# A change to a kernel

A Trainium2 kernel in raw Bass for eight cores. Each change is traced through the code before it is run; then its result is given, and at the end why.

## The inputs

From the reference program:

~~~python
D_MODEL = 1024
BATCH = 32
SEQ = 256
DEPTH = 1
DEC_BATCH = 4
DEC_SEQ = 1024
GRID_W = 64
CHUNK = 128
N_RET_HEADS = 4
RET_DK = D_MODEL // 8
RET_DV = D_MODEL // 4
RET_QK = N_RET_HEADS * RET_DK
RET_V = N_RET_HEADS * RET_DV
N_SG_GROUPS = 4
SG_WIDTH = D_MODEL
SG_GROUP = SG_WIDTH // N_SG_GROUPS
D_FF = ((8 * D_MODEL // 3 + 127) // 128) * 128
N_MOD = 9
ROPE_THETA = 10000.0
EPS = 1e-6
IN_SIZES = (RET_QK, RET_QK, RET_V, RET_V, SG_WIDTH, SG_WIDTH, 2 * D_MODEL)
IN_WIDTH = sum(IN_SIZES)
IN_SPLITS = tuple(int(s) for s in np.cumsum(IN_SIZES)[:-1])
def setup_inputs(seed: int = 0) -> dict:
    key = jax.random.key(seed)
    ks = jax.random.split(key, 24)
    nrm = lambda k, s, sc=1.0: jax.random.normal(k, s, jnp.float32) * sc
    D = D_MODEL
    base_logit = jnp.log(2.0 ** (5.0 + jnp.arange(N_RET_HEADS, dtype=jnp.float32)) - 1.0)
    return {
        "x_prompt": nrm(ks[0], (BATCH, SEQ, D)),
        "x_sample": nrm(ks[1], (DEC_BATCH, DEC_SEQ, D)),
        "state_ret_fwd": nrm(ks[2], (DEC_BATCH, DEPTH, N_RET_HEADS, RET_DK, RET_DV), 0.3),
        "state_ret_bwd": nrm(ks[3], (DEC_BATCH, DEPTH, N_RET_HEADS, RET_DK, RET_DV), 0.3),
        "c": nrm(ks[4], (DEC_BATCH, D)),
        "c_ctx": nrm(ks[5], (D,)),
        "w_ada": nrm(ks[6], (DEPTH, D, N_MOD * D), 0.3 * D ** -0.5),
        "b_ada": nrm(ks[7], (DEPTH, N_MOD * D), 0.1),
        "g_norm": 1.0 + nrm(ks[8], (DEPTH, 6, D), 0.1),
        "w_ffn1_in": nrm(ks[9], (DEPTH, D, 2 * D_FF), D ** -0.5),
        "w_ffn1_out": nrm(ks[10], (DEPTH, D_FF, D), D_FF ** -0.5),
        "w_in": nrm(ks[11], (DEPTH, D, IN_WIDTH), D ** -0.5),
        "ret_decay_logit": base_logit[None, None, :] + nrm(ks[12], (DEPTH, 2, N_RET_HEADS), 0.1),
        "g_ret": 1.0 + nrm(ks[13], (DEPTH, RET_V), 0.1),
        "w_ret_br": nrm(ks[14], (DEPTH, RET_V, D), RET_V ** -0.5),
        "g_sg": 1.0 + nrm(ks[15], (DEPTH, SG_WIDTH), 0.1),
        "b_sg": nrm(ks[16], (DEPTH, SG_WIDTH), 0.02),
        "w_sp": nrm(ks[17], (DEPTH, N_SG_GROUPS, CHUNK, CHUNK), CHUNK ** -0.5),
        "b_sp": 1.0 + nrm(ks[18], (DEPTH, N_SG_GROUPS, CHUNK), 0.1),
        "w_sg_br": nrm(ks[19], (DEPTH, SG_WIDTH, D), SG_WIDTH ** -0.5),
        "w_out": nrm(ks[20], (DEPTH, D, D), D ** -0.5),
        "w_ffn2_in": nrm(ks[21], (DEPTH, D, 2 * D_FF), D ** -0.5),
        "w_ffn2_out": nrm(ks[22], (DEPTH, D_FF, D), D_FF ** -0.5),
    }
~~~

## The kernel

This version passes the check below. Parts that the changes do not touch are left out, as marked.

~~~python
import numpy as np
from contextlib import ExitStack
import concourse.bass as bass
import concourse.mybir as mybir
from concourse.bass_utils import run_bass_kernel_spmd
F32 = mybir.dt.float32
BF16 = mybir.dt.bfloat16
AF = mybir.ActivationFunctionType
ALU = mybir.AluOpType
D = 1024
DFF = 2816
NTOK = 1536
EPS = 1e-6
NSLOT = 12
NJ = 22
# ... lines 16 to 21 left out
def slot_index():
    names = [("ada", r, q) for r in range(9) for q in range(4)]
    for L in (0, 2):
        names += [("w1", L, j) for j in range(NJ)]
        names += [("w2", L, s) for s in range(NJ // 2)]
    names += [("k", s) for s in range(2)] + [("q", s) for s in range(2)]
    for nm in ("v", "g", "vs"):
# ... lines 29 to 32 left out
    return {name: i for i, name in enumerate(names)}
class Marks:
# ... lines 35 to 41 left out
    def up(self, sem, *names, step=1):
        self.count[sem] = self.count.get(sem, 0) + step
        for name in names:
            self.value[name] = (sem, self.count[sem])
        return self.sems.get(sem), step
    def need(self, eng, *names):
        out = []
        for name in names:
            if name in self.value:
                sem, v = self.value[name]
                if v > self.passed.get((eng, sem), 0):
                    self.passed[(eng, sem)] = v
                    out.append((self.sems.get(sem), v))
        return out
# ... lines 56 to 58 left out
class Ring:
# ... lines 60 to 63 left out
    def restart(self):
        self.i = 0
        self.frees = {}
    def take(self, group, *frees):
        b = self.i % self.n
        self.i += 1
        before = self.frees.get(b, ())
        self.frees[b] = frees
        self.place[group] = b
        return b, before
    def take2(self, group, *frees):
# ... lines 75 to 77 left out
        before = self.frees.get(b, ()) + self.frees.get(b + 1, ())
        self.frees[b] = self.frees[b + 1] = frees
        self.place[group] = b
        return b, before
    def give(self, b, n, group, *frees):
        before = ()
        for i in range(b, b + n):
            before += self.frees.get(i, ())
            self.frees[i] = frees
# ... lines 87 to 100 left out
def chunks(G):
    return range(0, 8) if G == 0 else range(8, 12)
def tiles(G):
    return (0, 1) if G == 0 else (2,)
def order(on):
    on("setup")
    for c in range(4):
        on("sq", 0, c)
    on("ada0")
    on("pre", 0, 0)
    for c in range(4):
        on("pre", 0, c + 1)
        on("T", 0, c)
# ... lines 114 to 134 stand in the diff
            on("sq", 1, c - 2)
            on("pre", 1, c - 2)
        on("post", 0, c)
        if 3 <= c < 8:
            on("T", 1, c - 3)
    on("y3", 0, 0)
    on("T", 1, 5)
    on("sq", 1, 7)
    on("pre", 1, 7)
    on("y3", 0, 1)
    on("T", 1, 6)
    on("sq", 1, 8)
    on("pre", 1, 8)
    on("y3", 0, 2)
    on("post", 0, 9)
    on("T", 1, 7)
    on("y3", 0, 3)
    on("post", 0, 10)
    on("y3", 0, 4)
    on("K", 0, 7)
    on("post", 0, 11)
    on("sq", 1, 9)
    on("pre", 1, 9)
    on("T", 1, 8)
    on("K", 0, 6)
    on("UB", 7)
    on("sq", 1, 10)
    on("pre", 1, 10)
    on("T", 1, 9)
    on("K", 0, 5)
    on("UB", 6)
    on("sq", 1, 11)
    on("pre", 1, 11)
    on("T", 1, 10)
    on("K", 0, 4)
    on("UB", 5)
    on("T", 1, 11)
    for c in range(3, -1, -1):
        on("K", 0, c)
        on("UB", c + 1)
# ... lines 175 to 180 stand in the diff
            if first <= i - 2 <= last:
# ... lines 182 to 187 stand in the diff
                on("qd", G, i - 1)
            if first <= i - 3:
                on("rgT", G, i - 3)
            if first <= i - 2 <= last:
                on("norm", G, i - 2)
            if first <= i - 1 <= last:
                on("sc", G, i - 1)
            if i <= last:
                on("qa", G, i)
            if first <= i - 1 <= last:
# ... lines 198 to 209 stand in the diff
            on("sp", G, e, t)
        for e in range(8):
            for t in tiles(G):
                on("gates", G, e, t)
        if G == 0:
            for c in range(8):
                on("W", 0, c)
                if c >= 2:
                    on("sq", 2, c - 2)
                    on("pre", 2, c - 2)
                on("post", 1, c)
                if c >= 3:
                    on("T", 2, c - 3)
                if c % 2:
                    on("K", 1, 11 - c // 2)
                    if c > 1:
                        on("UB", 12 - c // 2)
            for c in (6, 7):
                on("sq", 2, c)
                on("pre", 2, c)
                on("T", 2, c - 1)
            on("UB", 8)
            on("T", 2, 7)
    for j in range(7):
        if j < 4:
            on("W", 1, 8 + j)
        if 2 <= j < 6:
            on("sq", 2, 6 + j)
            on("pre", 2, 6 + j)
        if j < 4:
            on("post", 1, 8 + j)
        on("hid", 2, j, 0)
        if j >= 3:
            on("T", 2, 5 + j)
        on("hid", 2, j, 1)
    for j in range(7):
        on("hid", 2, j, 2)
    for j in range(7, NJ):
        for t in range(3):
            on("hid", 2, j, t)
    for c in range(12):
        on("y", 2, c)
        on("post", 2, c)
    on("end")
def build_program():
# ... lines 255 to 258 left out
    x_in = dram("x_in", [NTOK, D])
# ... lines 260 to 264 left out
    s0_d = dram("s0", [2, 128, 1024])
# ... lines 266 to 268 left out
    st_out = dram("st_out", [3, 2, 2, 128, 1024], kind="ExternalOutput")
# ... lines 270 to 272 left out
    with es:
        def sb(name, shape, dt=F32):
            return es.enter_context(nc.sbuf_tensor("sb_" + name, shape, dt))
        U = sb("U", [128, 35840], BF16)
        Wt = [sb(f"W{i}", [128, 2048], BF16) for i in range(NSLOT)]
        hT = sb("hT", [128, 8, NTOK], BF16)
        xb = sb("xb", [128, 4, 1024])
        RA = sb("RA", [128, 1024])
        RB = sb("RB", [128, 1024])
        RG = sb("RG", [128, 1024])
        t1 = sb("t1", [128, 1024])
        xn = sb("xn", [128, 2, 1024], BF16)
        junk = sb("junk", [128, 1024], BF16)
        tmp3 = sb("tmp3", [128, 3, 512])
        SS = [sb("Sa", [128, 1024]), sb("Sb", [128, 1024])]
        Sfbf = sb("Sfbf", [128, 1024], BF16)
        MT = sb("MT", [128, 512])
        C = sb("C", [128, 8, 128])
        qdec = sb("qdec", [128, 2, 512], BF16)
        wspT = sb("wspT", [128, 4, 128], BF16)
        identB = sb("identB", [128, 128], BF16)
        cT32 = sb("cT32", [128, 8, 32], BF16)
# ... lines 295 to 303 left out
        xst = U[:, 11264:35840].bitcast(F32).rearrange("p (c d) -> p c d", d=1024)
        setf = U[:, 0:11264].bitcast(F32)
        small = setf[:, 0:NS]
        lgt = setf[:, 688:696]
        lg = setf[:, 696:704]
        karg = setf[:, 704:712]
        earg = setf[:, 720:1232]
        qe = setf[:, 1232:2256].rearrange("p (a e) -> p a e", e=512)
        bsp_b = setf[:, 2256:2768]
        wsp_n = U[:, 5536:6048].rearrange("p (g j) -> p g j", j=128)
# ... lines 314 to 321 stand in the diff
            return U[:, o:o + 1024]
        def Sb_(c):
            o = 8192 + c * 1024 if c < 8 else 20480 + (c - 8) * 1024
            return U[:, o:o + 1024]
        def k_(c):
            o = 24576 + (c if c < 8 else c - 8) * 512
            return U[:, o:o + 512]
# ... lines 329 to 335 left out
        rg = U[:, 30720:31744]
        kw = [U[:, 31744:32256], U[:, 32256:32768]]
        r_t = xn[:].rearrange("p a d -> p (a d)").bitcast(F32)
        sgl_ = [sgl, xb[:, 3, :]]
# ... lines 340 to 360 left out
        def ct_b(c_):
            if c_ == 7:
                return 0
            if c_ == 11:
                return 2
            return (1 if c_ < 8 else 2) if c_ % 2 else 0
# ... lines 367 to 372 left out
        def before_b(c_):
            return ("ld_s0b",) if c_ == 7 else ("Sf", 7) if c_ == 11 else ("Sb", c_ + 1)
        def before_f(c_):
            return ("ld_s0f",) if c_ == 0 else ("Sb", 8) if c_ == 8 else ("Sf", c_ - 1)
        def n_b(c_):
            return 7 - c_ if c_ < 8 else 27 - c_
# ... lines 379 to 391 stand in the diff
        slots = Slots()
        def pe_prog(pe):
            held = []
            def W(name):
                return Wt[slots.at(name) % NSLOT]
            def mm(out, lhsT, rhs, start, stop, *names):
# ... lines 398 to 400 left out
            def feat(group, b, before, wname, c0, rhs, ready, last, *names):
                for k in range(8):
# ... lines 403 to 405 left out
                    done = [slots.free(wname)] if last and k == 7 else []
                    mm(ps[:, b, :], w[:, k * 256 + c0:k * 256 + c0 + 128], rhs(k), k == 0, k == 7, *([group, *names] if k == 7 else []), *done)
            def toks(group, b, before, wname, cidx, last, inform):
                t_ = slice(cidx * 128, (cidx + 1) * 128)
                for k in range(8):
# ... lines 411 to 414 left out
                    names = [slots.free(nm)] if last and k % 4 == 3 else []
# ... lines 416 to 418 left out
            def toks2(group, wname, cidx, last, *frees, at=None):
                b, before = banks.take2(group, *frees) if at is None else banks.give(at, 2, group, *frees)
                for half in range(2):
                    toks(group, b + half, before, wname + (half,), cidx, last, half == 1)
            def setup():
# ... lines 424 to 428 left out
                for nm, row in (("RG", RG), ("RA", RA), ("RB", RB)):
                    b, before = banks.take2((nm + "_ps",), (nm + "0",))
                    for half in range(2):
                        for w in m.need("pe", ("ld_mod0",), ("onesf",), *before):
                            pe.wait_ge(*w)
                        mm(ps[:, b + half, :], onesf, row[0:1, half * 512:(half + 1) * 512], True, True, *([(nm + "_ps",)] if half else []))
                b, before = banks.take(("rs_ps",), ("C",))
# ... lines 436 to 438 left out
            def ada0():
                for r in (1, 0):
                    b, before = banks.take2(("mod_ps", r), ("mod_read", r))
                    for q in range(4):
                        nm = ("ada", r, q)
# ... lines 444 to 449 left out
            def ada(r):
                b, before = banks.take(("ada_ps", r), ("adar", r))
                for k in range(8):
                    for q in range(4):
                        nm = ("ada", r, q)
                        w = W(nm)
                        for x in m.need("pe", *before, ("w", nm), ("cT32",)):
# ... lines 457 to 460 left out
                        mm(ps[32 * q:32 * q + 32, b, 0:256], cT32[:, k, :], w[:, k * 256:(k + 1) * 256], k == 0, k == 7, *names)
            def T(L, cidx):
# ... lines 463 to 465 left out
                src = xn[:, (L * 12 + cidx) % 2, :]
                for k in range(8):
                    for w in m.need("pe", *before, ("xn", L, cidx), ("identB",)):
# ... lines 469 to 471 left out
            def hid(L, j, t):
# ... lines 473 to 476 left out
                b, before = banks.take(("b_ps", L, j, t), ("hid", L, j, t))
                feat(("b_ps", L, j, t), b, before, ("w1", L, j), 128, rhs, ready, t == 2)
            def y_mm(L, cidx, kk, half, b, before, last):
                nm = ("w2", L, kk // 2)
                w = W(nm)
                for x in m.need("pe", *before, ("w", nm), ("hid", L, 21, cidx // 4)):
                    pe.wait_ge(*x)
                names = [slots.free(nm)] if last and kk % 2 and half else []
                if kk == NJ - 1 and half:
                    names.append(("y_ps", L, cidx))
                o = (kk % 2) * 1024 + half * 512
                mm(ps[:, b + half, :], hidden[:, kk, cidx * 128:(cidx + 1) * 128], w[:, o:o + 512], kk == 0, kk == NJ - 1, *names)
            def y(L, cidx):
                b, before = banks.take2(("y_ps", L, cidx), ("y_read", L, cidx))
                for kk in range(NJ):
                    for half in range(2):
                        y_mm(L, cidx, kk, half, b, before, cidx == 11)
            def y3(L, part):
                if part == 0:
                    held[:] = [banks.take2(("y_ps", L, 9 + i), ("y_read", L, 9 + i)) for i in range(3)]
                for kk in range(8 * part, 8 * part + 8) if part < 2 else range(16, NJ):
                    for i in range(3) if part < 2 else (part - 2,):
                        for half in range(2):
                            y_mm(L, 9 + i, kk, half, *held[i], i == 2)
            def K(G, cidx):
                last = cidx == chunks(G)[0]
                group = ("k_ps", cidx)
                b, before = banks.give(banks.at(("T_ps", 1, 6)), 1, group, ("k_read", 7)) if cidx == 7 else banks.take(group, ("k_read", cidx))
                toks(("k_ps", cidx), b, before, ("k", G), cidx, last, True)
                toks2(("v_ps", cidx), ("v", G), cidx, last, ("v", cidx))
# ... lines 507 to 511 left out
            def UB(cidx):
                outer(("ub_ps", cidx), cidx, ("kbw", cidx), *banks.take2(("ub_ps", cidx), ("Sb", cidx)))
            def q(G, cidx):
                b, before = banks.give(7, 1, ("q_ps", cidx), ("q_read", cidx))
                toks(("q_ps", cidx), b, before, ("q", G), cidx, cidx == chunks(G)[-1], True)
# ... lines 517 to 536 left out
            def o(G, cidx):
                b, before = banks.give(0, 2, ("o_ps", cidx), ("normed", cidx))
                for h in range(4):
# ... lines 540 to 545 left out
                    for w in m.need("pe", ("qTd", cidx, 0), ("Sfbf", cidx)):
                        pe.wait_ge(*w)
                    mm(out, qTd[0][:, hs], Sfbf[:, ev], False, False)
                    for w in m.need("pe", ("qTd", cidx, 1), ("Sbbf", cidx)):
                        pe.wait_ge(*w)
                    mm(out, qTd[1][:, hs], Sb_(cidx)[:, ev], False, True, *([("o_ps", cidx)] if h == 3 else []))
            def rgT(G, cidx):
                b, before = banks.give(7, 1, ("rgT_ps", cidx), ("rgT", cidx))
                out = ps[:, b, :].bitcast(BF16)
                for e in range(8):
                    for w in m.need("pe", *before, ("rg", cidx)):
                        pe.wait_ge(*w)
                    ins = pe.transpose(out=out[:, e * 128:(e + 1) * 128], in_=rg[:, e * 128:(e + 1) * 128], identity=identB[:])
                ins.then_inc(*m.up("pe_sum", ("rgT_ps", cidx)))
            def vs(G, cidx):
                toks2(("vs_ps", cidx), ("vs", G), cidx, cidx == chunks(G)[-1], ("gvs", cidx), at={0: 2, 1: 4, 8: 2, 9: 4}.get(cidx))
            def u(G, e, t):
                last = t == tiles(G)[-1]
                b, before = banks.take(("u_ps", e, t), ("u", e, t))
                feat(("u_ps", e, t), b, before, ("u", G, e // 2), (e % 2) * 128, lambda k: hT[:, k, t * 512:(t + 1) * 512], [("hT", 1, 4 * t + 3)], last and e % 2 == 1)
            def sp(G, e, t):
                b, before = banks.take(("sp_ps", e, t), ("sp_read", e, t))
                for i, cidx in enumerate(range(4 * t, 4 * t + 4)):
                    for w in m.need("pe", *before, ("vn", cidx), ("wspT",)):
                        pe.wait_ge(*w)
                    mm(ps[:, b, i * 128:(i + 1) * 128], vn_(cidx)[:, e * 128:(e + 1) * 128], wspT[:, e // 2, :], True, True, *([("sp_ps", e, t)] if i == 3 else []))
            def gates(G, e, t):
                last = t == tiles(G)[-1]
# ... lines 574 to 578 left out
                feat(("gs_ps", e, t), b, before, ("gt", G, e), 128, hx, [], last)
# ... lines 580 to 582 left out
                feat(("sg_ps", e, t), b, before, ("br", G, e), 128, lambda k: su_[G][:, k, gt], [("su", 7, t)], last)
            def Wo(G, cidx):
                last = cidx == chunks(G)[-1]
                b, before = banks.take2(("y_ps", 1, cidx), ("y_read", 1, cidx))
                for kk in range(8):
                    nm = ("wo", G, kk // 2)
                    for half in range(2):
# ... lines 590 to 592 left out
                        names = [slots.free(nm)] if last and kk % 2 and half else []
# ... lines 594 to 597 left out
            steps = {"setup": setup, "ada0": ada0, "ada": ada, "T": T, "hid": hid, "y": y, "y3": y3, "K": K, "UB": UB, "q": q, "g": g, "kq": kq, "uf": uf, "sc": sc, "o": o, "rgT": rgT, "vs": vs, "u": u, "sp": sp, "gates": gates, "W": Wo}
            def on(name, *args):
                slots.stage += 1
                if name in steps:
                    steps[name](*args)
            slots.stage = 0
            order(on)
        def act_prog(a):
            junk_by = [("wspT",)]
            def setup():
# ... lines 608 to 611 left out
                a.activation(out=cT32[:].rearrange("p k (r s) -> p k r s", s=2), in_=c2.unsqueeze(2).to_broadcast([128, 8, 16, 2]), func=AF.Silu).then_inc(*m.up("act_tile", ("cT32",)))
# ... lines 613 to 615 left out
                for nm, row in (("RG", RG), ("RB", RB)):
                    for w in m.need("act", (nm + "_ps",)):
                        a.wait_ge(*w)
                    a.activation(out=two(row[:]), in_=pair(banks.at((nm + "_ps",))), func=AF.Copy).then_inc(*m.up("act_tile", (nm + "0",)))
# ... lines 620 to 637 left out
            def sq(L, cidx):
                n = L * 12 + cidx
                x = xst[:, cidx, :] if L == 0 else xb[:, (n - 12) % 4, :]
                for w in m.need("act", ("ld_xst", cidx) if L == 0 else ("x", L - 1, cidx), junk_by[0]):
# ... lines 642 to 644 left out
            def T(L, cidx):
                t = cidx // 4
                frees = [("b_ps", 0, 21, t)] if L == 1 else [("gs_ps", 7, t)] if L == 2 else []
                for w in m.need("act", ("T_ps", L, cidx), *frees):
# ... lines 649 to 651 left out
            def post(L, cidx):
# ... lines 653 to 658 left out
            def hid(L, j, t):
                i, before = tring.take(("gate", L, j, t), ("hid", L, j, t))
# ... lines 661 to 663 left out
            def K(G, cidx):
                frees = [("y_ps", 0, 11)] if G == 0 else [("ret_ps", 7, 1)]
                for w in m.need("act", ("v_ps", cidx), *frees):
                    a.wait_ge(*w)
                a.activation(out=two(v_(cidx)), in_=pair(banks.at(("v_ps", cidx))), func=AF.Copy).then_inc(*m.up("act_tile", ("v", cidx)))
            def store(n):
                done, where = (("Sb", 7 - n), (0, 1)) if n < 8 else (("Sf", n - 8), (0, 0)) if n < 16 else (("Sb", 27 - n), (0, 1)) if n < 20 else (("Sf", n - 12), (0, 0))
# ... lines 671 to 677 stand in the diff
                    store(n - 1)
                for w in m.need("act", before_b(cidx), ("cc",), ("y_ps", 0, 11) if cidx < 8 else ("ret_ps", 7, 1)):
                    a.wait_ge(*w)
                a.activation(out=Sb_(cidx), in_=S_in(n), func=AF.Identity, scale=cc[:, ct:ct + 1]).then_inc(*m.up("act_tile", ("Sbbf", cidx)))
            def kq(G, cidx):
                for w in m.need("act", ("kq_ps", cidx), *([("sc_ps", cidx - 1), ("qTd", cidx - 1, 1)] if cidx else [("y_ps", 0, 11)])):
                    a.wait_ge(*w)
                a.activation(out=kqT, in_=ps[:, banks.at(("kq_ps", cidx)), :].bitcast(BF16), func=AF.Copy).then_inc(*m.up("act_tile", ("kqT", cidx)))
            def uf(G, cidx):
# ... lines 687 to 689 left out
                frees = [("o_ps", cidx - 1)] if cidx else []
                for w in m.need("act", before_f(cidx), *frees):
                    a.wait_ge(*w)
                a.activation(out=Sfbf[:], in_=S_in(n), func=AF.Identity, scale=cc[:, ct:ct + 1]).then_inc(*m.up("act_tile", ("Sfbf", cidx)))
            def norm(G, cidx):
                b = banks.at(("o_ps", cidx))
                for h in range(4):
                    oo = ps[:, b + h // 2, (h % 2) * 256:(h % 2) * 256 + 256]
                    for w in m.need("act", ("onorm", cidx), ("rg", cidx - 1) if cidx % 8 else ("T_ps", 2, 7) if cidx else ("T_ps", 1, 11)):
# ... lines 699 to 706 left out
            def g(G, cidx):
                free = {0: ("y_ps", 0, 11), 1: ("st_x", 11), 8: ("vn", 6), 9: ("st_x", 19)}.get(cidx, ("rg", cidx - 2))
                for w in m.need("act", ("g_ps", cidx), free, ("xn", 1, 11) if G == 0 else ("xn", 2, 7)):
                    a.wait_ge(*w)
                a.activation(out=two(sgl_[cidx % 2]), in_=pair(banks.at(("g_ps", cidx))), func=AF.Silu).then_inc(*m.up("act_tile", ("sgl", cidx)))
            def vs(G, cidx):
                first, last = chunks(G)[0], chunks(G)[-1]
                if cidx == first + 1:
                    store(n_f(last))
                free = ("vn", cidx - 2) if cidx - 2 >= first else ("rg", last - 1 + cidx % 2)
# ... lines 717 to 730 left out
            steps = {"setup": setup, "sq": sq, "T": T, "post": post, "hid": hid, "K": K, "UB": UB, "rgT": rgT, "kq": kq, "uf": uf, "norm": norm, "g": g, "vs": vs, "u": u, "gates": gates}
            order(lambda name, *x: steps[name](*x) if name in steps else None)
        def dve_prog(v):
            t1_by = [("C",)]
            def setup():
# ... lines 736 to 744 left out
                v.scalar_tensor_tensor(out=two(RA[:]), in0=pair(banks.at(("RA_ps",))), scalar=1.0, in1=two(RG[:]), op0=ALU.add, op1=ALU.mult).then_inc(*m.up("dve_tile", ("RA0",)))
# ... lines 746 to 771 left out
                v.tensor_tensor(out=MT[:].rearrange("p (h i) -> p h i", i=128), in0=earg.rearrange("p (h i) -> p h i", i=128), in1=c(O_ID, 128).unsqueeze(1).to_broadcast([128, 4, 128]), op=ALU.add).then_inc(*m.up("dve_tile", ("MT0",)))
                for w in m.need("dve", ("MT0",)):
                    v.wait_ge(*w)
                v.tensor_scalar(out=MT[:], in0=MT[:], scalar1=128.0 ** -0.5, scalar2=0.0, op0=ALU.mult, op1=ALU.add).then_inc(*m.up("dve_tile", ("MT",)))
                for w in m.need("dve", ("qe",)):
                    v.wait_ge(*w)
                for a in range(2):
                    ins = v.tensor_scalar(out=qdec[:, a, :], in0=qe[:, a, :], scalar1=128.0 ** -0.5, scalar2=0.0, op0=ALU.mult, op1=ALU.add)
                ins.then_inc(*m.up("dve_tile", ("qdec",)))
                rs = ps[:, banks.at(("rs_ps",)), :]
                for e in range(8):
# ... lines 783 to 785 left out
                    ins = v.scalar_tensor_tensor(out=C[:, e, :], in0=rs[:, gs], scalar=cols[:, 16 + e:17 + e], in1=bsp_b[:, gs], op0=ALU.mult, op1=ALU.add)
                ins.then_inc(*m.up("dve_tile", ("C",)))
            def ada0():
                for half in range(2):
# ... lines 790 to 792 left out
                    v.tensor_tensor(out=t1[:, hs], in0=RG[:, hs], in1=ps[:, banks.at(("mod_ps", 1)) + half, :], op=ALU.mult).then_inc(*m.up("dve_tile", ("gmod", half), *([("mod_read", 1)] if half else [])))
                    for w in m.need("dve", ("gmod", half)):
                        v.wait_ge(*w)
                    v.tensor_tensor(out=RA[:, hs], in0=RA[:, hs], in1=t1[:, hs], op=ALU.add).then_inc(*m.up("dve_tile", ("RA", 0, 0)))
                for half in range(2):
# ... lines 798 to 800 left out
                    v.tensor_tensor(out=RB[:, hs], in0=RB[:, hs], in1=ps[:, banks.at(("mod_ps", 0)) + half, :], op=ALU.add).then_inc(*m.up("dve_tile", *([("RB", 0, 0), ("mod_read", 0)] if half else [])))
                t1_by[0] = ("RA", 0, 0)
            def ada(r):
                i = r // 3
                dst = SS[1][:, (r % 4) * 256:(r % 4) * 256 + 256]
                src = ps[:, banks.at(("ada_ps", r)), 0:256]
                kind = r % 3
                frees = [("st_row", r - 4)] if r >= 4 else []
                for w in m.need("dve", ("ada_ps", r), ("ld_quad",), *frees):
# ... lines 810 to 817 left out
            def pre(L, cidx):
                n = L * 12 + cidx
                x = xst[:, cidx, :] if L == 0 else xb[:, (n - 12) % 4, :]
                for w in m.need("dve", ("pre_rstd", L, cidx), ("RA", L, cidx // 8), ("RB", L, cidx // 8), t1_by[0]):
                    v.wait_ge(*w)
                v.scalar_tensor_tensor(out=t1[:], in0=x, scalar=rst[:, n:n + 1], in1=RA_(L, cidx)[:], op0=ALU.mult, op1=ALU.mult).then_inc(*m.up("dve_tile", ("xa", L, cidx)))
                prev = [("T_ps",) + divmod(n - 2, 12)] if n >= 2 else []
                if L == 2 and cidx in (0, 1, 8, 9):
                    prev.append(("vn", 7 if cidx < 2 else 11))
                for w in m.need("dve", ("xa", L, cidx), *prev):
                    v.wait_ge(*w)
                v.tensor_tensor(out=xn[:, n % 2, :], in0=t1[:], in1=RB_(L, cidx)[:], op=ALU.add).then_inc(*m.up("dve_tile", ("xn", L, cidx)))
                t1_by[0] = ("xn", L, cidx)
            def post(L, cidx):
                n = 36 + L * 12 + cidx
                x = xb[:, (n - 36) % 4, :]
                b = banks.at(("y_ps", L, cidx))
                for w in m.need("dve", ("post_rstd", L, cidx), ("RG", L, cidx // 8), t1_by[0]):
                    v.wait_ge(*w)
                v.scalar_tensor_tensor(out=two(t1[:]), in0=pair(b), scalar=rst[:, n:n + 1], in1=two(RG[:]), op0=ALU.mult, op1=ALU.mult).then_inc(*m.up("dve_tile", ("y_read", L, cidx)))
                for w in m.need("dve", ("y_read", L, cidx), ("ld_x", L, cidx)):
                    v.wait_ge(*w)
                v.tensor_tensor(out=x, in0=x, in1=t1[:], op=ALU.add).then_inc(*m.up("dve_tile", ("x", L, cidx)))
                t1_by[0] = ("x", L, cidx)
# ... lines 842 to 848 stand in the diff
                    v.wait_ge(*w)
                v.tensor_tensor(out=hidden[:, j, t * 512:(t + 1) * 512], in0=tmp3[:, i, :], in1=ps[:, banks.at(("b_ps", L, j, t)), :], op=ALU.mult).then_inc(*m.up("dve_tile", ("hid", L, j, t)))
            def rope_mul(src, cidx, ready, done):
                xv = src.rearrange("p (h d) -> p h d", d=128)
                x8 = src.rearrange("p (h d) -> p h d", d=64)
                for w in m.need("dve", ready, ("ld_rope",), t1_by[0]):
# ... lines 855 to 858 left out
            def rope_add(dst, cidx, ready, done, *frees):
# ... lines 860 to 862 left out
                for w in m.need("dve", ready, *frees):
# ... lines 864 to 867 left out
            def K(G, cidx):
                src = ps[:, banks.at(("k_ps", cidx)), :]
                if G == 0:
                    rope_mul(src, cidx, ("k_ps", cidx), ("k_read", cidx))
                    rope_add(k_(cidx), cidx, ("k_read", cidx), ("k", cidx), ("y_ps", 0, 11))
                else:
                    for w in m.need("dve", ("k_ps", cidx), ("uf_ps", 7), ("kq_ps", 7)):
                        v.wait_ge(*w)
                    v.tensor_copy(out=k_(cidx), in_=src).then_inc(*m.up("dve_tile", ("k", cidx), ("k_read", cidx)))
                for w in m.need("dve", ("k", cidx), ("kd",), ("ub_ps", cidx + 2) if cidx < 6 or cidx in (8, 9) else ("uf_ps", 7) if G else ("y_ps", 0, 11)):
                    v.wait_ge(*w)
                v.tensor_tensor(out=kw[cidx % 2].rearrange("p (h d) -> p h d", d=128), in0=k_(cidx).rearrange("p (h d) -> p h d", d=128), in1=kd[:, 4:8].unsqueeze(2).to_broadcast([128, 4, 128]), op=ALU.mult).then_inc(*m.up("dve_tile", ("kbw", cidx)))
            def state(psn, cidx, n, ct, d, prev, cast, done, *frees):
                b = banks.at((psn, cidx))
                for h in range(4):
                    col = 8 + ct * 8 + d * 4 + h
                    hv = slice(h * 256, (h + 1) * 256)
                    for w in m.need("dve", (psn, cidx), ("cc",), prev, cast, *frees):
                        v.wait_ge(*w)
                    ins = v.scalar_tensor_tensor(out=S_out(n)[:, hv], in0=S_in(n)[:, hv], scalar=cc[:, col:col + 1], in1=ps[:, b + h // 2, (h % 2) * 256:(h % 2) * 256 + 256], op0=ALU.mult, op1=ALU.add)
# ... lines 888 to 895 stand in the diff
                state("uf_ps", cidx, n, ct_f(cidx), 0, before_f(cidx), ("Sfbf", cidx), ("Sf", cidx), *S_free(n), *other)
            def q(G, cidx):
                src = ps[:, banks.at(("q_ps", cidx)), :]
                if G == 0:
                    rope_mul(src, cidx, ("q_ps", cidx), ("q_read", cidx))
                else:
# ... lines 902 to 904 left out
            def qa(G, cidx):
                if G == 0:
                    rope_add(qrot_(cidx), cidx, ("q_read", cidx), ("qrot", cidx), *([("kq_ps", cidx - 1)] if cidx else [("y_ps", 0, 11)]))
            def qd(G, cidx):
                for w in m.need("dve", ("kqT", cidx), ("qdec",), *([("o_ps", cidx - 1)] if cidx else [])):
                    v.wait_ge(*w)
                v.tensor_tensor(out=qTd[0], in0=qT, in1=qdec[:, 0, :], op=ALU.mult).then_inc(*m.up("dve_tile", ("qTd", cidx, 0)))
            def o(G, cidx):
# ... lines 913 to 915 left out
                for h in range(4):
                    for w in m.need("dve", ("o_ps", cidx), *([("ovar", cidx - 2)] if cidx >= 2 else []), *([("vn", 6 + i)] if G else [])):
# ... lines 918 to 930 left out
            def rg_(G, cidx):
                for w in m.need("dve", ("normed", cidx), ("sgl", cidx), *([("rgT_ps", cidx - 1)] if cidx else [("y_ps", 0, 11)])):
                    v.wait_ge(*w)
                v.tensor_tensor(out=rg, in0=r_t, in1=sgl_[cidx % 2], op=ALU.mult).then_inc(*m.up("dve_tile", ("rg", cidx)))
            def sc(G, cidx):
                for w in m.need("dve", ("sc_ps", cidx), ("MT",), *([("o_ps", cidx - 1)] if cidx else [])):
                    v.wait_ge(*w)
                v.tensor_tensor(out=Pm, in0=ps[:, banks.at(("sc_ps", cidx)), :], in1=MT[:], op=ALU.mult).then_inc(*m.up("dve_tile", ("Pm", cidx)))
            def vs(G, cidx):
# ... lines 940 to 942 left out
                for h in range(2):
                    for w in m.need("dve", ("gvs", cidx), ("vn", cidx - 2) if cidx - 2 >= chunks(G)[0] else ("ovar", chunks(G)[-1] - 1 + i)):
# ... lines 945 to 950 left out
                for w in m.need("dve", ("vmv", cidx), ("normed", chunks(G)[-1] - 1 + i)):
                    v.wait_ge(*w)
                v.tensor_scalar(out=rn[:, i, 0:1], in0=mv[:, i, 1:2], scalar1=EPS, scalar2=0.0, op0=ALU.add, op1=ALU.add).then_inc(*m.up("dve_tile", ("vvar", cidx)))
            def vn(G, cidx):
# ... lines 955 to 958 left out
                v.tensor_scalar(out=vn_(cidx), in0=src, scalar1=mv[:, i, 0:1], scalar2=rn[:, i, 0:1], op0=ALU.subtract, op1=ALU.mult).then_inc(*m.up("dve_tile", ("vn", cidx)))
            def sp(G, e, t):
                nt = len(tiles(G))
# ... lines 962 to 966 left out
                for w in m.need("dve", ("sp_ps", e, t), ("cols",), ("C",), ("su",) + prev if prev[0] >= 0 else t1_by[0]):
                    v.wait_ge(*w)
                v.scalar_tensor_tensor(out=half.rearrange("p (a q) -> p a q", q=128), in0=src, scalar=cols[:, 8 + e:9 + e], in1=C[:, e:e + 1, :].to_broadcast([128, 4, 128]), op0=ALU.mult, op1=ALU.add).then_inc(*m.up("dve_tile", ("sp_read", e, t)))
# ... lines 970 to 985 left out
            steps = {"setup": setup, "ada0": ada0, "ada": ada, "pre": pre, "post": post, "hid": hid, "K": K, "UB": UB, "q": q, "qa": qa, "qd": qd, "uf": uf, "sc": sc, "o": o, "rg": rg_, "vs": vs, "vn": vn, "sp": sp, "gates": gates}
            order(lambda name, *a: steps[name](*a) if name in steps else None)
        def pool_prog(g):
# ... lines 989 to 991 left out
            def setup():
                g.dma_start(out=wsp_n, in_=w_sp.rearrange("g i j -> i g j")).then_inc(*m.up("ld_wsp", ("ld_wsp",), step=16))
            def weights():
                while at["load"] < len(names):
# ... lines 996 to 1002 left out
                    key = name if name[0] in ("ada", "w1", "w2") else name[:1] + name[2:]
                    g.dma_start(out=Wt[i % NSLOT][:], in_=w_all[WIDX[key]]).then_inc(*m.up(f"w{i % NSLOT}", ("w", name), step=16))
# ... lines 1005 to 1013 left out
            def sq(L, cidx):
                rstd(L * 12 + cidx, ("pre_ssq", L, cidx), ("pre_rstd", L, cidx))
            def post(L, cidx):
# ... lines 1017 to 1025 left out
            def vs(G, cidx):
# ... lines 1027 to 1030 left out
            def q(G, cidx):
                frees = [("ub_ps", cidx)] if cidx - 2 < chunks(G)[0] else [("uf_ps", cidx - 2)]
                for w in m.need("pool", ("k", cidx), ("kd",), *frees):
                    g.wait_ge(*w)
                g.tensor_tensor(out=kw[cidx % 2].rearrange("p (h d) -> p h d", d=128), in0=k_(cidx).rearrange("p (h d) -> p h d", d=128), in1=kd[:, 0:4].unsqueeze(2).to_broadcast([128, 4, 128]), op=ALU.mult).then_inc(*m.up("pool_tile", ("kfw", cidx)))
            def kq(G, cidx):
                for w in m.need("pool", ("kqT", cidx), ("qdec",), *([("o_ps", cidx - 1)] if cidx else [])):
                    g.wait_ge(*w)
                g.tensor_tensor(out=qTd[1], in0=qT, in1=qdec[:, 1, :], op=ALU.mult).then_inc(*m.up("pool_tile", ("qTd", cidx, 1)))
# ... lines 1040 to 1045 left out
            def sp(G, e, t):
                if e >= 6 and t == tiles(G)[0]:
                    gain(G, e - 6)
            def gates(G, e, t):
                if e < 6 and t == tiles(G)[0]:
                    gain(G, e + 2)
            steps = {"setup": setup, "sq": sq, "post": post, "norm": norm, "vs": vs, "q": q, "kq": kq, "sp": sp, "gates": gates}
            def on(name, *args):
                at["stage"] += 1
                if name in steps:
                    steps[name](*args)
# ... lines 1057 to 1062 stand in the diff
                s.dma_start(out=RA[0:1, :], in_=mod0_d[1]).then_inc(*m.up("ld_mod0", step=16))
                s.dma_start(out=RG[0:1, :], in_=mod0_d[2]).then_inc(*m.up("ld_mod0", ("ld_mod0",), step=16))
                s.dma_start(out=small[:, O_ID:O_A], in_=small_d[:, O_ID:O_A]).then_inc(*m.up("ld_id", ("ld_id",), step=16))
# ... lines 1066 to 1081 stand in the diff
                s.dma_start(out=dst[:], in_=rows_s[r, sl:sl + 1, :].partition_broadcast(128)).then_inc(*m.up("ld_" + nm, done, step=16))
# ... lines 1083 to 1089 stand in the diff
            def ada(r):
                for w in m.need("sp", ("adar", r)):
                    s.wait_ge(*w)
                for q in range(4):
# ... lines 1094 to 1121 stand in the diff
                for w in m.need("sp", ("x", L, cidx)):
                    s.wait_ge(*w)
# ... lines 1124 to 1132 stand in the diff
                    for w in m.need("sp", ("hid", 0, 21, 2)):
                        s.wait_ge(*w)
                    s.dma_start(out=rope_t, in_=rope_d).then_inc(*m.up("ld_rope", ("ld_rope",), step=16))
# ... lines 1136 to 1142 stand in the diff
        m.sems = {name: es.enter_context(nc.semaphore(name)) for name in sorted(m.count)}
        m.restart()
        banks.restart()
        tring.restart()
        block = es.enter_context(nc.Block())
        block.tensor(pe_prog)
        block.scalar(act_prog)
# ... lines 1150 to 1167 left out
def kernel(x_prompt, x_sample, state_ret_fwd, state_ret_bwd, c, c_ctx, w_ada, b_ada, g_norm,
# ... lines 1169 to 1189 left out
    base_small[:, O_GRET:O_GRET + 8] = f(g_ret)[0].reshape(8, 128).T
    base_small[:, O_GSG:O_GSG + 8] = f(g_sg)[0].reshape(8, 128).T
    base_small[:, O_BSG:O_BSG + 8] = f(b_sg)[0].reshape(8, 128).T
# ... lines 1193 to 1205 left out
    col0 = {"q": 0, "k": 512, "v": 1024, "g": 2048, "u": 3072, "vs": 4096}
    for name, i in widx.items():
        kind, dst = name[0], w_all[i]
        if kind == "ada":
            o = name[1] * D + name[2] * 256
            dst.reshape(128, 8, 256)[:] = ada_v[:, :, o:o + 256]
        elif kind == "w1":
# ... lines 1213 to 1215 left out
        elif kind == "w2":
            dst.reshape(128, 2, D)[:] = w2_v[name[1]][:, 2 * name[2]:2 * name[2] + 2]
        elif kind == "wo":
            dst.reshape(128, 2, D)[:] = wo_v[:, 2 * name[1]:2 * name[1] + 2]
        elif kind == "u":
            o = col0["u"] + name[1] * 256
            dst.reshape(128, 8, 256)[:] = in_v[:, :, o:o + 256]
        elif kind in ("br", "gt"):
# ... lines 1224 to 1234 left out
    for cid in range(8):
# ... lines 1236 to 1242 left out
        x_in = np.ascontiguousarray(np.concatenate([xa, x_prompt[pb_], x_prompt[pc_]], axis=0))
# ... lines 1244 to 1249 left out
        s0 = np.zeros((2, 128, 1024), np.float32)
        if smp is not None:
# ... lines 1252 to 1254 left out
            s0[0] = state_ret_fwd[smp, 0].transpose(1, 0, 2).reshape(128, 1024)
            s0[1] = state_ret_bwd[smp, 0].transpose(1, 0, 2).reshape(128, 1024)
        m = dict(shared)
        m.update({"x_in": x_in, "small": sm, "rope": rope, "s0": s0})
# ... lines 1259 to 1282 left out
~~~

## The check

Each version is built for the chip and then run in the instruction-level simulator with its race detector on. The run must end, and the outputs must be finite and agree with the reference within bounds. A version can fail by a data race, a semaphore race, a deadlock, NaN or inf, wrong values, a read of memory that it has not written, or a refusal by the build. The simulator fills memory that was never written with NaN and refuses most reads of bytes that still belong to an earlier tile. The race detector takes semaphore waits and drains, with what follows from them, as order. Queue order serves between TensorE's matmuls and transposes, except in the row-tile case below; on another engine it does not order a compute instruction's write after an earlier compute instruction's read, whatever the distance. It also counts as data races, when nothing orders them, two engines on one PSUM bank and 32-partition quadrant, reads included; two matmuls from different row tiles of one tiling mode into one bank and quadrant; and two Pool instructions in which different Q7 cores both read or both write the same 16 partitions, the cores being counted from each operand's start partition. A wait on an engine's compute instruction covers its earlier compute instructions. Most reads of SBUF or PSUM bytes last written under another tensor's name are refused, padding included.

## Change 1, to the kernel above

~~~diff
--- before.py
+++ after.py
@@ -114,21 +114,27 @@
         if c < 2:
             on("ada", c)
         on("sq", 0, c + 4)
-    for t in range(3):
-        for j in range(4):
-            c = 4 * t + 4 + j
-            if c + 1 < 12:
-                on("pre", 0, c + 1)
-            on("hid", 0, j, t)
-            if c < 12:
-                on("T", 0, c)
-            if c + 4 < 12:
-                on("sq", 0, c + 4)
-    for j in range(4, NJ):
+    for i, (j, t) in enumerate([(j, 0) for j in range(4)] + [(j, t) for j in range(8) for t in range(2) if j > 3 or t]):
+        if i < 3:
+            on("pre", 0, i + 5)
+        elif 11 <= i < 15:
+            on("pre", 0, i - 3)
+        on("hid", 0, j, t)
+        if i < 4:
+            on("T", 0, i + 4)
+        elif 12 <= i:
+            on("T", 0, i - 4)
+        if 7 <= i < 11:
+            on("sq", 0, i + 1)
+        if i == 11:
+            on("ada", 2)
+    for j in range(8):
+        on("hid", 0, j, 2)
+    for j in range(8, NJ):
         for t in range(3):
             on("hid", 0, j, t)
-        if j % 2 == 0 and j <= 16:
-            on("ada", j // 2)
+        if j % 2 == 0 and j <= 18:
+            on("ada", j // 2 - 1)
     for c in range(9):
         on("y", 0, c)
         if c >= 2:
@@ -175,6 +181,7 @@
     on("UB", 0)
     for G in range(2):
         first, last = chunks(G)[0], chunks(G)[-1]
+        blocks = [(e, t) for e in range(8) for t in tiles(G)]
         for i in range(first, last + 4):
             if i <= last:
                 on("q", G, i)
@@ -182,6 +189,9 @@
                 on("o", G, i - 2)
             if i == last + 2:
                 on("vs", G, first)
+            if i == last + 3:
+                on("vs", G, first + 1)
+                on("u", G, *blocks[0])
             if first <= i - 1 <= last:
                 on("kq", G, i - 1)
                 on("uf", G, i - 1)
@@ -198,12 +208,11 @@
                 on("g", G, i - 1)
             if first <= i - 2 <= last:
                 on("rg", G, i - 2)
-        for c in chunks(G)[1:]:
+        on("vn", G, first)
+        for c in chunks(G)[2:]:
             on("vs", G, c)
             on("vn", G, c - 1)
         on("vn", G, last)
-        blocks = [(e, t) for e in range(8) for t in tiles(G)]
-        on("u", G, *blocks[0])
         for i, (e, t) in enumerate(blocks):
             if i + 1 < len(blocks):
                 on("u", G, *blocks[i + 1])
@@ -314,8 +323,8 @@
         ones = U[:, 6048:6176]
         cT128 = U[:, 6176:7200].rearrange("p (k r) -> p k r", r=128)
         onesf = setf[0:1, 3600:3728]
-        RA_ = lambda L, c: RG if L == 0 and c >= 8 else RA
-        RB_ = lambda L, c: SS[0] if L == 0 and c >= 8 else RB
+        RA_ = lambda L, c: RA if L == 2 or c < 8 else SS[1] if L else RG
+        RB_ = lambda L, c: RB if L == 2 or c < 8 else SS[0]
         quad = xb[:].rearrange("p a d -> p (a d)")[:, 0:3840].rearrange("p (r e) -> p r e", e=256)
         def v_(c):
             o = c * 1024 if c < 8 else 16384 + (c - 8) * 1024
@@ -379,13 +388,11 @@
         def n_f(c_):
             return 8 + c_ if c_ < 8 else 12 + c_
         def S_out(n):
-            return SS[(n // 2) % 2]
+            return xb[:, 0, :] if n < 2 else SS[(n // 2) % 2][:]
         def S_in(n):
-            if n == 8:
-                return xb[:, 2, :]
-            return SS[(n // 2) % 2 if n % 2 or n == 0 else 1 - (n // 2) % 2][:]
+            return xb[:, 0, :] if n == 0 else xb[:, 2, :] if n == 8 else S_out(n if n % 2 else n - 1)
         def S_free(n):
-            return [("st_s", n - 3)] if n % 2 == 0 and n not in (0, 2) else []
+            return [("st_s", n - 3)] if n % 2 == 0 and n > 4 else [("xn", 1, 11)] if n in (2, 4) else []
         m = Marks()
         banks = Ring(8)
         tring = Ring(3)
@@ -671,7 +678,7 @@
                 cidx, d = done[1], where[1]
                 for w in m.need("act", done):
                     a.wait_ge(*w)
-                a.dma_start(out=st_out[cidx // 4, (cidx % 4) // 2, d], in_=S_out(n)[:]).then_inc(*m.up(f"st_s{(n // 2) % 2}", ("st_s", n), step=16))
+                a.dma_start(out=st_out[cidx // 4, (cidx % 4) // 2, d], in_=S_out(n)).then_inc(*m.up(f"st_s{(n // 2) % 2}", ("st_s", n), step=16))
             def UB(cidx):
                 ct, n = ct_b(cidx), n_b(cidx)
                 if n % 2 == 0 and n not in (0, 16):
@@ -842,7 +849,7 @@
             def hid(L, j, t):
                 i = tring.at(("gate", L, j, t))
                 if L == 0:
-                    frees = [("C",), ("qdec",), ("MT",), ("cT32",)] + ([("xn", 0, 11)] if j >= 4 else [])
+                    frees = [("C",), ("qdec",), ("MT",), ("cT32",)] + ([("xn", 0, 11)] if j >= 8 else [("xn", 0, 7)] if j == 7 else [])
                 else:
                     frees = [("ret_ps", 7, 2), ("sg_ps", 7, 2)] + ([("y_ps", 1, 11), ("vn", 11)] if j >= 6 else [])
                 for w in m.need("dve", ("b_ps", L, j, t), ("silu", L, j, t), *frees):
@@ -888,8 +895,7 @@
                 ins.then_inc(*m.up("dve_tile", done))
             def UB(cidx):
                 n = n_b(cidx)
-                other = [("st_row", r) for r in (5, 6, 7, 8)] if n == 2 else []
-                state("ub_ps", cidx, n, ct_b(cidx), 1, before_b(cidx), ("Sbbf", cidx), ("Sb", cidx), *S_free(n), *other)
+                state("ub_ps", cidx, n, ct_b(cidx), 1, before_b(cidx), ("Sbbf", cidx), ("Sb", cidx), *S_free(n))
             def uf(G, cidx):
                 n = n_f(cidx)
                 other = [("Sb", 0)] if n == 8 else []
@@ -1057,6 +1063,8 @@
                 weights()
             order(on)
         def sp_prog(s):
+            def load_xst(i):
+                s.dma_start(out=xst[:, i, :], in_=x_in[i * 128:(i + 1) * 128, :]).then_inc(*m.up(f"ld_xst{i}", ("ld_xst", i), step=16))
             def setup():
                 s.dma_start(out=small[:, O_P127:NS], in_=small_d[:, O_P127:NS]).then_inc(*m.up("ld_small", ("ld_small",), step=16))
                 s.dma_start(out=RB[0:1, :], in_=mod0_d[0]).then_inc(*m.up("ld_mod0", step=16))
@@ -1066,16 +1074,19 @@
                 s.dma_start(out=lgt, in_=rows_d[:, R_LG:R_LG + 8].partition_broadcast(128)).then_inc(*m.up("ld_lgt", ("ld_lgt",), step=16))
                 s.dma_start(out=small[:, O_A:O_P127], in_=small_d[:, O_A:O_P127]).then_inc(*m.up("ld_tab", ("ld_tab",), step=16))
                 s.dma_start(out=bsp_b, in_=rows_d[:, R_BSP:R_BSP + 512].partition_broadcast(128)).then_inc(*m.up("ld_bsp", ("ld_bsp",), step=16))
-                for i in range(4):
-                    s.dma_start(out=xst[:, i, :], in_=x_in[i * 128:(i + 1) * 128, :]).then_inc(*m.up(f"ld_xst{i}", ("ld_xst", i), step=16))
+                load_xst(0)
                 for w in m.need("sp", ("quad0",)):
                     s.wait_ge(*w)
                 for q in range(4):
                     s.dma_start(out=quad[32 * q:32 * q + 2].rearrange("p r e -> p (r e)"), in_=quad_d[q]).then_inc(*m.up("ld_quad", ("ld_quad",), step=16))
+                for w in m.need("sp", ("w", ("ada", 1, 3))):
+                    s.wait_ge(*w)
+                for i in range(1, 4):
+                    load_xst(i)
                 for w in m.need("sp", ("w", ("ada", 0, 2))):
                     s.wait_ge(*w)
                 for i in range(4, 8):
-                    s.dma_start(out=xst[:, i, :], in_=x_in[i * 128:(i + 1) * 128, :]).then_inc(*m.up(f"ld_xst{i}", ("ld_xst", i), step=16))
+                    load_xst(i)
             def row(dst, nm, r, sl, done, *frees):
                 for w in m.need("sp", ("st_row", r), *frees):
                     s.wait_ge(*w)
@@ -1083,7 +1094,7 @@
             def load_x(n):
                 L, cidx = divmod(n, 12)
                 src = x_in if L == 0 else xs
-                held = [("rg", 7)] if n == 15 else [("rg", 11)] if n == 23 else [("Sf", 0), ("Sfbf", 0)] if n == 14 else []
+                held = [("rg", 7)] if n == 15 else [("rg", 11)] if n == 23 else [("Sf", 0), ("Sfbf", 0)] if n == 14 else [("st_s", 1), ("Sb", 5), ("Sbbf", 5)] if n == 12 else []
                 for w in m.need("sp", *([("st_x", n - 12)] if L else [("adar", 8)]), *held, *([("st_x", n - 4), ("xn",) + divmod(n + 8, 12)] if n >= 4 else [])):
                     s.wait_ge(*w)
                 s.dma_start(out=xb[:, n % 4, :], in_=src[cidx * 128:(cidx + 1) * 128, :]).then_inc(*m.up(f"ld_x{n % 4}", ("ld_x", L, cidx), step=16))
@@ -1094,28 +1105,37 @@
                     s.dma_start(out=rows_s[r, :, q * 256:(q + 1) * 256], in_=SS[1][32 * q:32 * q + 2, (r % 4) * 256:(r % 4) * 256 + 256]).then_inc(*m.up(f"st_row{r}", ("st_row", r), step=16))
                 if r == 1:
                     for i in range(8, 12):
-                        s.dma_start(out=xst[:, i, :], in_=x_in[i * 128:(i + 1) * 128, :]).then_inc(*m.up(f"ld_xst{i}", ("ld_xst", i), step=16))
+                        load_xst(i)
                     row(SS[0], "s0", 0, 1, ("RB", 0, 1))
                     row(RG, "RG", 1, 1, ("RA", 0, 1), ("RA", 0, 0))
                 if r == 2:
                     row(RG, "RG", 2, 0, ("RG", 0, 0), ("xn", 0, 11))
-                    s.dma_start(out=SS[0][:], in_=s0_d[1]).then_inc(*m.up("ld_s0", ("ld_s0b",), step=16))
                 if r == 4:
                     row(RB, "RB", 3, 0, ("RB", 1, 0), ("xn", 0, 11))
                     row(RA, "RA", 4, 0, ("RA", 1, 0), ("xn", 0, 11))
                 if r == 8:
-                    for n in range(2):
+                    row(SS[0], "s0", 3, 1, ("RB", 1, 1), ("xn", 0, 11))
+                    row(SS[1], "s1", 4, 1, ("RA", 1, 1), *[("st_row", i) for i in (5, 6, 7, 8)])
+                    for n in range(3):
                         load_x(n)
             def pre(L, cidx):
-                if cidx == 7 and L:
-                    row(RB, "RB", 3 * L, 1, ("RB", L, 1), ("xn", L, 7))
-                    row(RA, "RA", 3 * L + 1, 1, ("RA", L, 1), ("xn", L, 7))
-                if cidx == 11 and L == 1:
-                    for w in m.need("sp", ("st_x", 10), ("xn", 1, 10)):
+                if (L, cidx) == (2, 7):
+                    row(RB, "RB", 6, 1, ("RB", 2, 1), ("xn", 2, 7))
+                    row(RA, "RA", 7, 1, ("RA", 2, 1), ("xn", 2, 7))
+                if L == 1 and cidx < 9:
+                    load_x(cidx + 3) if cidx + 3 < 12 else None
+                if L == 1 and cidx in (8, 10):
+                    for w in m.need("sp", ("st_x", cidx), ("xn", 1, cidx)):
                         s.wait_ge(*w)
-                    s.dma_start(out=xb[:, 2, :], in_=s0_d[0]).then_inc(*m.up("ld_s0", ("ld_s0f",), step=16))
+                    s.dma_start(out=xb[:, cidx - 8, :], in_=s0_d[1 if cidx == 8 else 0]).then_inc(*m.up("ld_s0", ("ld_s0b",) if cidx == 8 else ("ld_s0f",), step=16))
+            def K(G, cidx):
+                if cidx == 0:
                     row(RB, "RB", 6, 0, ("RB", 2, 0), ("xn", 1, 11))
                     row(RA, "RA", 7, 0, ("RA", 2, 0), ("xn", 1, 11))
+                    row(RG, "RG", 5, 0, ("RG", 1, 0), ("x", 0, 11))
+            def qa(G, cidx):
+                if cidx in (4, 5):
+                    load_x(8 + cidx)
             def post(L, cidx):
                 n = L * 12 + cidx
                 dst = y_out if L == 2 else xs
@@ -1124,9 +1144,9 @@
                 s.dma_start(out=dst[cidx * 128:(cidx + 1) * 128, :], in_=xb[:, n % 4, :]).then_inc(*m.up(f"st_x{n % 4}", ("st_x", n), step=16))
                 if cidx == 7:
                     row(RG, "RG", 3 * L + 2, 1, ("RG", L, 1))
-                if cidx == 11 and L < 2:
-                    row(RG, "RG", 3 * L + 5, 0, ("RG", L + 1, 0))
-                if n + 2 < 36:
+                if (L, cidx) == (1, 11):
+                    row(RG, "RG", 8, 0, ("RG", 2, 0))
+                if L and n + 2 < 36:
                     load_x(n + 2)
             def y(L, cidx):
                 if L == 0 and cidx == 0:
@@ -1136,7 +1156,7 @@
             def end():
                 for w in m.need("sp", ("st_s", 21), ("st_s", 23), *[("st_x", n) for n in range(32, 36)]):
                     s.wait_ge(*w)
-            steps = {"setup": setup, "ada": ada, "pre": pre, "post": post, "y": y, "end": end}
+            steps = {"setup": setup, "ada": ada, "pre": pre, "post": post, "K": K, "qa": qa, "y": y, "end": end}
             order(lambda name, *a: steps[name](*a) if name in steps else None)
         for prog in (pe_prog, act_prog, dve_prog, pool_prog, sp_prog):
             prog(Dry())
~~~

### Trace

Step 1. Hunks in order.
- `order`: the first FFN's `hid` is regrouped to 16 trips over t 0 and 1 for j 0..7, then t 2. `ada(2)` goes to i == 11, `ada(3..8)` to j 8..18.
- Mixer tail: `vs(first+1)` and the first `u` move into trip last+3.
- `RA_`/`RB_`: L = 1, c >= 8 now reads SS[1] and SS[0].
- `S_out`/`S_in`/`S_free`: backward n = 0, 1 live in `xb[:, 0, :]`. The free lists change for n = 2 and 4.
- `store` and DVE `UB`: the `[:]` goes, and so does the `st_row` wait at n = 2.
- `hid` frees: `xn(0,11)` from j 8, `xn(0,7)` for j 7.
- SP: staged xst loads, s0 into xb0, second rows into SS, row loads moved to `K(0,0)`, x loads moved to `pre(1,c)` and `qa(4)`, `qa(5)`.

Step 2. Regrouped FFN. The list has 4 + 4 + 8 = 16 entries. Trip 0 does pre(0,5), hid(0,0,0), T(0,4). Trip 3 does T(0,7), one trip after pre(0,7). Trip 4 is hid(0,0,1), after T(0,7). Trip 11 does pre(0,8); trip 12 does pre(0,9) and T(0,8); trip 15 does T(0,11). `pre` needs T of n-2: pre(0,10) at trip 13 needs T(0,8) at trip 12. This order holds.

Step 3. Do weights run out of slots? `w1` frees at t == 2, so j 0..7 stay held: 8 slots, plus four for ada(2) makes 12 = NSLOT. The next tenant, w1 8, needs the slot that w1 0 frees in the t = 2 pass, before hid(0,8,0). `Slots` itself is left out, but the count fits.

Step 4. hidden against xst. Row j starts at element 1536j; xst starts at 11264. j 6 ends at 10752. j 7 spans 10752..12288 and touches chunk 0 only, under `("xn", 0, 7)`. j 8 spans 12288..13824 and touches chunks 0 and 1, under `("xn", 0, 11)`. Closed by those two waits.

Step 5. SP blocks in `ada(2)` on `xn(0,11)`, whose `pre` comes at trip 14. Can pre(0,8..11) need a later SP item? Their rows and xst chunks are issued at `ada(1)`, earlier, so no cycle is seen.

Step 6. SS as the row buffers. `row(SS[0], "s0", 3, 1, ..., ("xn", 0, 11))` follows the last L = 0 reader of SS[0]. SS[1] was staging for `ada`; the row waits on st_row 5..8, which cover columns 1, 2, 3, 0 of `r % 4`, and `ada(8)` already waited for st_row 4. Then `xn(1,11)` frees both for n = 2 (SS[1]) and n = 4 (SS[0]). The removed `st_row` wait at n = 2 is implied by that chain.

Step 7. Semaphore `ld_s0`: RB(0,1) = 16, RB(1,1) = 32, s0b = 48, s0f = 64. s0b is issued after xn(1,8), when DVE has passed 32. s0f is issued after xn(1,10); DVE runs UB(7) before that, and its `state` waits on `("Sbbf", 7)`, so ACT has passed 48 as well. Each wait precedes the next increment.

Step 8. x loads. pre(1,0) issues load_x(3); pre(1,1) issues load_x(4), waiting for st_x 0 and xn(1,0); pre(1,8) issues load_x(11), before post(0,11). s0b goes to xb0 after st_x 8 and xn(1,8). s0f goes to xb2 after st_x 10 and xn(1,10). No cycle, and every load precedes its reader.

Step 9. The state through xb0. n = 0 (c 7) is in place in xb0; n = 1 (c 6) in place; `store(1)` reads xb0; n = 2 (c 5) reads `S_out(1)` = xb0 and writes SS[1]. n = 4 reads SS[1] and writes SS[0]. n = 6 reads SS[0], writes SS[1], and waits for st_s 3. Values flow correctly. xb0 is next overwritten by load_x(12) at `qa(0,4)`, under `[("st_s", 1), ("Sb", 5), ("Sbbf", 5)]`. Those names cover every printed reader of xb0, if the st_s wait really means store(1).

Step 10. Does that wait mean store(1)? `store` increments `f"st_s{(n // 2) % 2}"`: n = 1 gives st_s0, n = 3 st_s1, n = 5 st_s0, n = 7 st_s1. So st_s 1 is st_s0 >= 16, and st_s 5 is st_s0 >= 32. Who used to wait for 16 before store(5) was issued? Old `S_free(4)` was `[("st_s", 1)]`: DVE waited on it before n = 4, and store(5), issued by ACT at UB(1) after `("Sb", 2)` (n = 5), came after that. The new code gives `[("xn", 1, 11)] if n in (2, 4)`, so that wait is gone.

Step 11. Is there another path? n = 5 has no free list. n = 6 waits for st_s 3, on st_s1. ACT's wait before store(5) is Sb 2 only. DVE's chain n = 2..5 reads xb0 but never waits for the DMA. The only remaining wait for 16 is SP's, at load_x(12). SP reaches it after K(0,0)'s rows and then waits for Sb 5, and nothing in UB(4..1) depends on SP's load_x(12). So store(5)'s increments are ordered neither after store(1)'s completion nor after SP's wait. The Trainium skill's DMA page states that a DMA's 16 increments come from engines that finish independently, that completion is not FIFO per issuing engine, and that two DMAs in flight on one semaphore let a wait pass before the first has landed. SP's wait for 16 can therefore be met by a mix of store(1) and store(5).

Step 12. Do the other pairs keep the rule? st_s 3 is waited for at n = 6, before store(7); st_s 5 at n = 8, before the next st_s0 store. st_x is chained through load_x. Only the pair 1 and 5 lost its order.

Step 13. Mixer tail. `vs(first+1)` on ACT needs rg(last), issued at trip last+2; it now stands at last+3. DVE needs normed(last), of trip last+2 too. Its banks come through `give` at 4 with the old frees, and the early `u` takes the ring's next bank with that bank's frees. The ACT `u` body is left out; no fault is visible in the printed lines.

Step 14. Weighing. Data flow, slots and row buffers hold. The fault is the missing wait for st_s 1 before store(5) on st_s0. It lies in the program's order, not its timing: even if store(1) finishes early, store(5)'s increment stays unordered with SP's wait. A data race on xb0 would be its consequence, but the ambiguous wait is met first. The forecast is a semaphore race on st_s0.

Verdict before the run: it fails with a semaphore race (chance of passing: 14 in 100).

### Result

The version failed with a semaphore race.

~~~text
SemaphoreRace: Activation (I-7603) increments semaphore 143:st_s0 from 16 to 32 and is not ordered after SP (I-11156)'s wait for it >= 16, which can be met by Activation (I-7583) (incremented it to 16) and also by this update: on hardware the wait may pass after either.
~~~

## Trying a fix

Steps 10 and 11 found this. I-7603 is store(5), I-7583 is store(1), both on st_s0 (semaphore 143); I-11156 is SP's wait at `load_x(12)`. Restoring `("st_s", 1)` at n = 4 in `S_free` puts store(5), through Sb 2, behind the increments SP counts.

~~~diff
--- before.py
+++ after.py
@@ -393,5 +393,5 @@
             return xb[:, 0, :] if n == 0 else xb[:, 2, :] if n == 8 else S_out(n if n % 2 else n - 1)
         def S_free(n):
-            return [("st_s", n - 3)] if n % 2 == 0 and n > 4 else [("xn", 1, 11)] if n in (2, 4) else []
+            return ([("st_s", n - 3)] if n % 2 == 0 and n > 2 else []) + ([("xn", 1, 11)] if n in (2, 4) else [])
         m = Marks()
         banks = Ring(8)
~~~

DVE waits for st_s0 >= 16 before n = 4, so Sb 3, Sb 2 and store(5) follow store(1)'s completion. An increment ordered after the counted ones is safe for SP's wait too. store(1) is issued at n = 2, so no cycle arises. Counts and space stay unchanged. The remaining risk is a second fault hidden behind the first, in the mixer tail or the left-out bodies. Chance of passing: 82 in 100.

The patched version passed the check.

The run confirms that the wait at n = 4 ends the race, and that no second fault showed behind it in the simulator; the patched version was not run on a chip. The patch cures the fault. It gives up a freedom the change had won: state 4 must again wait until `store(1)` has landed, though it does not touch `xb[:, 0, :]`. A wait for `("st_s", 1)` in ACT just before `store(5)` would also serve (not run).

## Why change 1 failed

Two DMAs in flight on one semaphore can fill a count before the first has finished; an increment that a wait did not count is safe only when ordered after the wait, or after the increments it counted. The first part is from the Trainium skill's DMA page. Before the change, `S_free(4)` gave that order.

On a chip the wait could pass early and `load_x(12)` overwrite `xb[:, 0, :]` while `store(1)` still reads it (not run).

The trace in hindsight. Steps 10 and 11 decided it. Step 12 holds too: `(n // 2) % 2` gives 1 for n = 7 and 0 for n = 9, so the next st_s0 store is n = 9 at the earliest, and the wait in `S_free(8)` comes before it. Steps 3 and 13 rested partly on left-out bodies (`Slots`, ACT `u`). The patched version, which differs by one DVE wait at n = 4, passed, and that settles for the simulator the doubts about slots, row buffers and the moved `vs` and `u`, with that wait in place.

To carry over. When a change removes a wait on a DMA's completion because its buffer moved, check whether that wait also kept a later DMA on the same semaphore from being issued early, and whether a new waiter for the old count now exists.
